# A change to a kernel

A Trainium2 kernel in raw Bass. Each change is traced through the code before it is run; then its result is given, and at the end why.

## The inputs

From the reference program:

~~~python
D_MODEL = 1024
BATCH = 1
SEQ = 256
DEPTH = 2
DEC_BATCH = 8
DEC_SEQ = 4
PAST_LEN = 1024
PAGE_SIZE = 128
N_A_LAYERS = DEPTH // 2
N_B_LAYERS = DEPTH - N_A_LAYERS
EPS = 1e-6
NEG = -1e30
CHUNK = 128
D_AV = 2 * D_MODEL
A_GROUPS = 8
A_GROUP_DIM = D_AV // A_GROUPS
HEAD_DIM = 64
WINDOWS = (128, 512, 2048)
DILATIONS = (1, 4, 16)
N_GROUPS_B = len(WINDOWS)
HPG = 4
N_HEADS_B = N_GROUPS_B * HPG
ATT_W = N_HEADS_B * HEAD_DIM
PEER_HEADS = 8
N_KEYS = 128
N_EXPERTS = N_KEYS * N_KEYS
D_QUERY = 256
D_HALF = D_QUERY // 2
PEER_TOPK = 16
PEER_BLOCK = 256
kernel_name = "yoco_gmlp_dilated_peer_step"
_drawn_inputs = setup_inputs
def setup_inputs(seed: int = 0) -> dict:
    key = jax.random.key(seed)
    ks = jax.random.split(key, 24)
    f32 = jnp.float32
    def nrm(k, shape, scale):
        return jax.random.normal(k, shape, f32) * scale
    def gain(k, shape):
        return 1.0 + 0.05 * jax.random.normal(k, shape, f32)
    lens = [min(w, PAST_LEN) for w in WINDOWS]
    return {
        'x_prompt': nrm(ks[0], (BATCH, SEQ, D_MODEL), 1.0),
        'x_sample': nrm(ks[1], (DEC_BATCH, DEC_SEQ, D_MODEL), 1.0),
        'cache_kv_w128': nrm(ks[2], (DEC_BATCH, lens[0], 2, HPG, HEAD_DIM), 1.0),
        'cache_kv_w512': nrm(ks[3], (DEC_BATCH, lens[1], 2, HPG, HEAD_DIM), 1.0),
        'cache_kv_w2048': nrm(ks[4], (DEC_BATCH, lens[2], 2, HPG, HEAD_DIM), 1.0),
        'a_norm': gain(ks[5], (N_A_LAYERS, D_MODEL)),
        'a_w_in': nrm(ks[6], (N_A_LAYERS, D_MODEL, 2 * D_AV), D_MODEL ** -0.5),
        'a_v_norm': gain(ks[7], (N_A_LAYERS, D_AV)),
        'a_w_s': nrm(ks[8], (N_A_LAYERS, A_GROUPS, CHUNK, CHUNK), 0.5 * CHUNK ** -0.5),
        'a_b_s': 1.0 + 0.1 * jax.random.normal(ks[9], (N_A_LAYERS, A_GROUPS, CHUNK), f32),
        'a_w_out': nrm(ks[10], (N_A_LAYERS, D_AV, D_MODEL), D_AV ** -0.5),
        'kv_norm': gain(ks[11], (D_MODEL,)),
        'w_kv': nrm(ks[12], (D_MODEL, 2 * ATT_W), D_MODEL ** -0.5),
        'b_norm': gain(ks[13], (N_B_LAYERS, D_MODEL)),
        'b_w_q': nrm(ks[14], (N_B_LAYERS, D_MODEL, ATT_W), D_MODEL ** -0.5),
        'b_w_o': nrm(ks[15], (N_B_LAYERS, ATT_W, D_MODEL), ATT_W ** -0.5),
        'ffn_norm': gain(ks[16], (DEPTH, D_MODEL)),
        'peer_w_q': nrm(ks[17], (DEPTH, D_MODEL, PEER_HEADS * D_QUERY), D_MODEL ** -0.5),
        'peer_sub_keys': nrm(ks[18], (DEPTH, 2, N_KEYS, D_HALF), D_HALF ** -0.5),
        'peer_u': nrm(ks[19], (DEPTH, N_EXPERTS, D_MODEL), D_MODEL ** -0.5),
        'peer_v': nrm(ks[20], (DEPTH, N_EXPERTS, D_MODEL), PEER_HEADS ** -0.5),
        'final_norm': gain(ks[21], (D_MODEL,)),
    }
def setup_inputs(seed=0):
    import zlib
    import numpy as np
    out = dict(_drawn_inputs(seed))
    spreads = {}
    factors = {'b_norm': 3.868}
    for name, (base, spread) in spreads.items():
        noise = np.random.default_rng([zlib.crc32(name.encode()), seed]).standard_normal(out[name].shape)
        drawn = base * np.exp(spread * noise) if base else spread * noise
        out[name] = __import__('jax').numpy.asarray(drawn.astype(out[name].dtype))
    for name, factor in factors.items():
        out[name] = (out[name] * factor).astype(out[name].dtype)
    return out
~~~

## The kernel

This version passes the check below. Parts that the changes do not touch are left out, as marked.

~~~python
from contextlib import ExitStack
import numpy as np
import concourse.bass as bass
from concourse import mybir
F32 = mybir.dt.float32
F16 = mybir.dt.float16
F32R = mybir.dt.float32r
U32 = mybir.dt.uint32
ACT = mybir.ActivationFunctionType
ALU = mybir.AluOpType
AXX = mybir.AxisListType.X
P = 128
# ... lines 13 to 25 left out
TOP = 16
NK = 128
NQ = 4
EQ = NK // NQ
GT = 8
NGG = T // GT
# ... lines 32 to 41 stand in the diff
RH = 2
CREDIT = 3
GATE_PARTS = 2
GATE_SCALE = 2.0 ** 14
NG, HPG, HD = 3, 4, 64
# ... lines 47 to 65 left out
HBLK = BLK // 2
HI_SLOTS = 4
HI_LEAD, LO_LEAD = 3, 2
SPLIT = 7 * EQ
SLOTS_EARLY = 2
# ... lines 71 to 83 stand in the diff
TO_ACT = [("v", 12), ("u", FC), ("s0", 9), ("U0", NK), ("kt", 4 * NB), ("s1", 9), ("U1", NK)]
TO_DVE = [("gate", FC), ("wo", DC), ("q0", HP), ("e0", 3), ("V0", NQ * DC),
          ("qb", AC), ("k", AC), ("sc", 2), ("ps", 24), ("ob", DC), ("q1", HP), ("e1", 3),
          ("V1", NQ * DC)]
MEAN_BANK = {1: 7, 2: 3, 3: 3, 4: 3, 5: 7}
def due(done, of, gates):
    _, _, per, (first, last) = gates
    return min(per, max(0, (16 * done - first * of) * per // ((last - first) * of)))
def gated_after(gates):
    out = {h: [] for h in range(EQ + 1)}
    first, per = gates[1], gates[2]
    for it in range(1 if gates == LAST_DOWN else 2):
        for s in range(128):
            for j in range(due(s, 128, gates), due(s + 1, 128, gates)):
                out[16 * it + s // 8 + 1].append(first + per * it + j)
# ... lines 99 to 107 left out
def build(nc, i, o):
    A0, D0 = starts(TO_ACT), starts(TO_DVE)
    with ExitStack() as ctx:
# ... lines 111 to 115 left out
        def place(name, shape, dt=F32):
            at = cursor["at"]
            size = int(np.prod(shape[1:])) * (2 if dt == F16 else 4)
# ... lines 119 to 136 left out
        halves, _ = place("halves", [P, 2, T], F16)
        parts, _ = place("parts", [P, GATE_PARTS, T], F16)
        iota_twice, _ = place("iota_twice", [P, NK, 2], F16)
# ... lines 140 to 143 left out
        hots, hots_at = place("hots", [P, 2304])
# ... lines 145 to 154 left out
        ps = ctx.enter_context(nc.psum_tensor("ps", [P, 8, 512], F32))
# ... lines 156 to 179 left out
        eq = big[:, EQ * T + 4096:EQ * T + 5120].bitcast(F16)
        tv = view(work, 0, HP, TOP)
        ti = work[:, 256:512].bitcast(U32).rearrange("p (a b) -> p a b", a=HP)
        tif = work[:, 512:768].bitcast(F16).rearrange("p (s c) -> p s c", s=2)
        cs = view(work, 768, PH, TOP)
        pos = work[:, 896:1024].bitcast(U32)
        pos12 = work[:, 1024:1280].bitcast(U32).rearrange("p (a b) -> p a b", a=2)
        posf = work[:, 1280:1408].bitcast(F16).rearrange("p (s n) -> p s n", s=2)
        gs = view(work, 1536, 2 * PH + SH, TOP)
        gsum = view(work, 1920, 2 * PH + SH)
# ... lines 190 to 203 stand in the diff
        av = view(mid, 0, 3, AW)
        dist = view(mid, 2304, NG, 2, 256)
        Qz = view(work, 0, AC, 544)
        Qd = view(mid, 5568, AC, 2 * NSAMP)
        hkv = view(work, 3264, DC, T)
# ... lines 209 to 234 left out
        act_full, act_free = sem("act_full"), sem("act_free")
# ... lines 236 to 256 left out
        gate_full, gate_free = sem("gate_full"), sem("gate_free")
        gates_moved = sem("gates_moved")
        gates_saved = [sem(f"gates_saved{k}") for k in range(2)]
        gates_back = [sem(f"gates_back{k}") for k in range(IN_SLOTS)]
        gates_used = sem("gates_used")
# ... lines 262 to 278 left out
        def _(sp):
            sp.dma_start(gains[:], i["gains"]).then_inc(gains_loaded, 16)
            for k in range(NX):
                piece = slice(k * DC // NX, (k + 1) * DC // NX)
                sp.dma_start(xT[:, piece, :], i["xT"][:, piece, :]).then_inc(x_loaded[k], 16)
                half = slice(k % 2 * HBLK, (k % 2 + 1) * HBLK)
                sp.dma_start(ring[:, k // 2, half], i["w_in_v"][k // 2, :, half]).then_inc(
                    landed[k // 2] if k % 2 else first_half[k // 2], 16)
            n = 0
            for name in ("w_in_v", "w_in_u", "w_out", "peer_q0", "U0", "V0", "w_q", "w_k", "w_v",
# ... lines 289 to 291 left out
                src = i[name]
                if name.startswith("U"):
                    vsrc = i["V" + name[1]]
                    per = 64 // NQ
                    order = [(src, 0), (src, per)]
                    for q in range(NQ):
                        order.append((vsrc, q * per))
                        if q + 2 < NQ:
                            order.append((src, (q + 2) * per))
                    for s, b0 in order:
                        with sp.Fori(0, per // R) as it:
# ... lines 303 to 305 left out
                        n += per
                    continue
                for b in range(src.shape[0]):
# ... lines 309 to 313 left out
                    sp.dma_start(ring[:, n % R, :], src[b]).then_inc(landed[n % R], 16)
# ... lines 315 to 320 left out
        def _(pool):
# ... lines 322 to 337 left out
            def load_cache(b, which, done):
                for g in range(NG):
                    n, s = CK[g], CS[g]
                    rows = cache[g][b].rearrange("(r s) k c -> r s k c", r=n)
                    if g < 2:
                        d = Kc[0:n, b, COFF[g]:COFF[g] + s * 256].rearrange("p (s c) -> p s c", s=s)
                        pool.dma_start(d, rows[:, 0:s, which, :]).then_inc(done, 16)
                        continue
# ... lines 346 to 366 stand in the diff
            pool.wait_ge(x_ready, 2)
            pool.memset(Qz, 0.0).then_inc(queries_cleared, 1)
            pool.memset(Qd, 0.0).then_inc(queries_cleared, 1)
            pool.memset(zeros, 0.0).then_inc(queries_cleared, 1)
            for b in range(5, NB):
# ... lines 372 to 378 left out
            for b in range(NB):
                pool.wait_ge(act_free, A0["kt"] + 4 * (b + 1))
                load_cache(b, 1, vc_loaded)
            pool.wait_ge(dve_free, D0["k"] + AC)
            pool.dma_start(o["kT"], ak).then_inc(kv_saved, 16)
# ... lines 384 to 390 stand in the diff
        @block.tensor
        def _(pe):
            state = {"block": 0, "half": 0}
            def arrived(n, i4=None, rounds=0):
                want = 16 * (n // R + 1)
                pe.wait_ge(landed[n % R], want if i4 is None else i4 * (16 * rounds) + want)
                return n % R
            def act_bank(stage, k):
                if k < 4:
                    if A0[stage] > 0:
                        pe.wait_ge(act_free, A0[stage])
                else:
                    pe.wait_ge(act_free, A0[stage] + k - 3)
# ... lines 404 to 427 left out
            def mixer_u():
                for h in range(16):
                    pe.wait_ge(elo_made, 16 + h + 1)
                    if h < 4:
                        pe.wait_ge(act_free, A0["u"] - 3 if h < 3 else A0["u"] - 2)
                    else:
                        pe.wait_ge(act_free, A0["u"] + h - 3)
# ... lines 435 to 448 left out
                    if h == GATE_LAG:
                        pe.wait_ge(v_ready, 1)
                        pe.wait_ge(ws_ready, 1)
                        pe.wait_ge(act_free, A0["u"])
# ... lines 453 to 455 left out
            def project_queries(layer):
                e0, d0 = 16 * (layer + 3), D0[f"q{layer}"]
                pe.wait_ge(act_free, A0[f"s{layer}"])
                def eight(it):
                    for h in range(8):
                        pe.wait_ge(elo_made, e0 + h + 1 if it is None else it * 8 + (e0 + h + 1))
                        pe.wait_ge(dve_free, d0 + h - 3 if it is None else it * 8 + (d0 + h - 3))
                        for c in range(DC):
                            if it is None and h == 0:
# ... lines 465 to 477 left out
                        if it is None and h == 1:
# ... lines 479 to 489 left out
            for fg in range(4):
                if fg >= 2:
                    pe.wait_ge(act_free, 3 * (fg - 1))
# ... lines 493 to 544 left out
            def peer(layer):
# ... lines 546 to 568 left out
                                rows = slice(32 * g4, 32 * g4 + 32)
                                last = pe.matmul(ps[rows, b, a * 32:(a + 1) * 32], eg[rows, m, a, 0:32],
                                                 ident[rows, rows], start=True, stop=True)
                        last.then_inc(dve_full, 1)
                def gate_groups(gates, done, of, it):
# ... lines 574 to 593 stand in the diff
                    k0 = A0[f"U{layer}"] + q * EQ
                    pe.wait_ge(act_free, A0[f"U{layer}"])
                    for j in range(EQ):
                        r = arrived(n0 + j // 2)
                        if j == EQ - SLOTS_EARLY:
                            slot_transposes()
                        pe.wait_ge(act_free, k0 + j - 3)
# ... lines 601 to 617 left out
                def up(q, gates=None):
                    h0 = state["half"]
                    k0 = A0[f"U{layer}"] + q * EQ
                    with pe.Fori(0, 2) as it:
                        for h in range(16):
                            pe.wait_ge(lo_made, it * 16 + (h0 + h + 1))
                            pe.wait_ge(act_free, it * 16 + (k0 + h - 3))
                            for c in range(DC):
# ... lines 626 to 629 left out
                                gate_groups(gates, h * DC + c, 16 * DC, it)
                    state["half"] += EQ
                    state["block"] += EQ // 2
                def down(q, gates=None):
                    h0 = state["half"]
                    k0 = D0[f"V{layer}"] + q * DC
                    c0 = (layer * NQ + q) * len(CCHUNKS)
                    def half_of_stage(it, gates):
                        for h in range(16):
                            dc = h // 4
                            if h % 4 == 0:
                                pe.wait_ge(dve_free, it * 4 + (k0 + dc - 1))
                            pe.wait_ge(lo_made, it * 16 + (h0 + h + 1))
                            for t in range(8):
                                e = (h % 4) * 8 + t
                                for k, (e0, _) in enumerate(CCHUNKS):
                                    if dc == 0 and e == e0:
                                        pe.wait_ge(C_lo_made, c0 + k + 1)
                                last = product(ps[:, 4 + dc % 2, 0:T], h, t, C_hi[:, e, :], C_lo[:, q % 2, e, :],
                                               e == 0, e == EQ - 1)
                                if e == EQ - 1:
                                    last.then_inc(dve_full, 1)
                                gate_groups(gates, h * 8 + t, 128, it)
                    if gates == LAST_DOWN:
                        half_of_stage(0, gates)
                        half_of_stage(1, None)
                    else:
                        with pe.Fori(0, 2) as it:
                            half_of_stage(it, gates)
                    state["half"] += EQ
                    state["block"] += EQ // 2
                pe.wait_ge(h_ready, (1 + 2 * layer) * DC + DC)
                up_whole(0)
# ... lines 663 to 669 stand in the diff
                down(2)
                down(3)
            peer(0)
            def turn_keys(b):
                pe.wait_ge(k_landed[b], 16 * 4)
# ... lines 675 to 685 left out
            def key_products(b):
                pe.wait_ge(act_free, A0["kt"] + 4 * (b + 1))
# ... lines 688 to 691 left out
                for g in (1, 2, 0):
                    n = CK[g] * CS[g]
                    for c in range(2):
                        dst = ps[c * 64:c * 64 + 64, 6, 0:512] if g == 1 else (
                            ps[c * 64:c * 64 + 64, 7, SC_AT[g] - 512:SC_AT[g] - 512 + n])
                        last = pe.matmul(dst, Qz[:, 2 * g + c, 64 * b:64 * b + 64],
# ... lines 698 to 763 left out
            def turned_bank():
                if turned["n"] < 2:
                    pe.wait_ge(act_free, A0["s1"])
# ... lines 767 to 770 left out
            def turn_unit(u):
                m = u % 2
                pe.wait_ge(pp_out, u + 1)
                for half in range(m + 1):
                    b = turned_bank()
                    for g in range(NG):
                        last = pe.transpose(ps[:, b, g * P:(g + 1) * P], Pps[m][:, g, half * P:(half + 1) * P], ident[:])
                    last.then_inc(turned_full, 1)
                assert turned["n"] == TURNED[u]
            def turn_samples():
                pe.wait_ge(sm_out, 1)
                for k0, k1 in ((0, 4), (4, 7)):
                    b = turned_bank()
                    for k in range(k0, k1):
                        last = pe.transpose(ps[:, b, (k - k0) * P:(k - k0 + 1) * P], Ss[:, k * P:(k + 1) * P], ident[:])
# ... lines 786 to 792 left out
            for fg in range(3):
                r = arrived(state["block"])
                for m, (t0, tn) in enumerate(TILES):
                    n = 3 * fg + m
                    if n < 2:
                        pe.wait_ge(act_free, A0["s1"])
# ... lines 799 to 813 left out
            def sample_place(half, g):
                n = half * NG + g
# ... lines 816 to 818 left out
            for half in range(2):
                for g in range(NG):
# ... lines 821 to 825 left out
                    for n, blk in enumerate(blocks):
                        for k in range(4):
                            b_ = 4 * half + k
                            at = COFF[g] + n * 256
                            last = pe.matmul(sample_place(half, g)[32 * k:32 * k + 32], PsT[:, blk, 16 * b_:16 * b_ + 32],
# ... lines 831 to 833 left out
            for u in range(8):
                h, m = u // 2, u % 2
                if u == 4:
                    pe.wait_ge(samples_moved, 1)
                    for half in range(2):
                        for g in range(NG):
                            for pr in range(2):
                                last = pe.transpose(sample_place(half, g)[:, pr * P:(pr + 1) * P],
                                                    sampled[:, half * NG + g, pr * P:(pr + 1) * P], ident[:])
# ... lines 843 to 848 left out
                for g in range(NG):
                    f0 = g * 256 + h * HD
                    for half in range(m + 1):
                        last = pe.matmul(ps[row:row + HD, u % 2, g * P:(g + 1) * P], av[:, half, f0:f0 + HD],
                                         PpT(u)[:, half * NG + g, :], start=(half == 0), stop=(half == m))
# ... lines 854 to 872 left out
        first_split_block.append(first_split_block[0] + SPLIT // 2 + 3 + 3 + 3 + 3 + 8 + EQ // 2)
        @block.scalar
        def _(act):
            def full(stage, k):
                act.wait_ge(act_full, A0[stage] + k + 1)
                return k % 4
            def norm_part(nth, e0=None):
# ... lines 880 to 885 left out
                for k in range(NX if nth < 5 else 0):
# ... lines 887 to 889 left out
                    dst = squares_in_wide if nth <= 2 else hT
                    act.activation(dst[:, piece, :], xT[:, piece, :], ACT.Square).then_inc(squares, 1)
                if e0 is not None:
# ... lines 893 to 917 left out
            for k in range(16):
# ... lines 919 to 923 left out
                if hf == 3:
# ... lines 925 to 928 left out
                    for m, (t0, tn) in enumerate(TILES):
                        act.wait_ge(act_full, 3 * fg + m + 1)
                        act.activation(v[0:tn, m, fg * 512:(fg + 1) * 512], ps[0:tn, 3 * (fg % 2) + m, :],
                                       ACT.Gelu_apprx_tanh, scale=root_cols[0:tn, m:m + 1]).then_inc(act_free, 1)
            act.wait_ge(act_free, A0["u"])
# ... lines 934 to 941 left out
            for c in range(FC):
# ... lines 943 to 947 left out
                act.wait_ge(act_full, A0["u"] + c + 1)
                act.activation(uT[:, c, :], ps[:, c % 4, 0:T], ACT.Gelu_apprx_tanh).then_inc(act_free, 1)
# ... lines 950 to 954 left out
            def peer(layer):
                e0 = 16 * (layer + 3)
                src = hT if layer == 0 else gained_in_wide
                for c in range(DC):
# ... lines 959 to 962 left out
                    act.activation(eh_hi[:, c, :], src[:, c, :], ACT.Copy).then_inc(eh_hi_made, 1)
# ... lines 964 to 969 left out
                def upper_part(k, it=None, per=16):
                    n = layer * SPLIT + k
                    bl = block0 + k // 2
                    want = 16 * (bl // R + 1)
                    act.wait_ge(landed[bl % R], want if it is None else it * (2 * per) + want)
                    if n >= HI_SLOTS or it is not None:
                        begun = n - HI_SLOTS + 2
                        act.wait_ge(halves_begun, begun if it is None else it * per + begun)
# ... lines 978 to 994 stand in the diff
                        act.activation(C_hi[:, e0:e1, :], C[:, q % 2, e0:e1, :], ACT.Copy).then_inc(C_hi_made, 1)
                def up(nth, q, split=None):
                    k0 = nth * EQ + HI_LEAD
                    u0 = A0[f"U{layer}"] + q * EQ
                    def step(h, it=None):
                        upper_part(k0 + h, it, 8)
                        act.wait_ge(act_full, u0 + h + 1 if it is None else it * 8 + (u0 + h + 1))
                        e = h if it is None else it * 8 + h
                        act.activation(C[:, q % 2, e, :], ps[:, h % 4, 0:T], ACT.Gelu_apprx_tanh).then_inc(act_free, 1)
                    if split is not None:
                        gates_applied(split)
# ... lines 1006 to 1020 stand in the diff
                        if split is not None:
                            upper_C(split, CCHUNKS[h:h + 1])
                    with act.Fori(1, EQ // 8) as it:
                        for h in range(8):
                            step(h, it)
                def down(nth, split=None):
                    k0 = nth * EQ + HI_LEAD
                    n = 0
                    if split == 0:
                        gates_applied(split)
                        upper_C(split, CCHUNKS[:4])
                        upper_part(k0)
                        upper_C(split, CCHUNKS[4:])
                        n = 1
                    if split == 3:
                        act.wait_ge(dve_full, D0[f"V{layer}"] + 3 * DC)
                        upper_C(split, CCHUNKS[6:])
                    if nth == 3:
# ... lines 1039 to 1045 stand in the diff
                        upper_part(k0 + k)
                    left = min(EQ, SPLIT - k0)
                    if nth == 5:
                        with act.Fori(1, EQ // 8 - 1) as it:
                            for k in range(8):
                                upper_part(k0 + k, it, 8)
                        for h in range(EQ - 8, EQ):
                            upper_part(k0 + h)
                            at = {29: (0, 3), 30: (3, 5), 31: (5, 6)}.get(h)
                            if at:
                                if h == 29:
                                    gates_applied(3)
                                act.wait_ge(halves_begun, layer * SPLIT + nth * EQ + h + 1)
                                upper_C(3, CCHUNKS[at[0]:at[1]])
                        return
                    with act.Fori(1, left // 8) as it:
                        for k in range(8):
                            upper_part(k0 + k, it, 8)
                    for k in range(left // 8 * 8, left):
                        upper_part(k0 + k)
                if layer == 0:
                    act.wait_ge(av_saved, 16 * 2)
                for m in range(2):
                    for g4 in range(4):
                        b = full(f"s{layer}", 4 * m + g4)
                        act.activation(S2[:, m, g4 * 512:(g4 + 1) * 512], ps[:, b, :], ACT.Copy).then_inc(act_free, 1)
                b = full(f"s{layer}", 8)
                act.activation(Ssam.rearrange("p a b -> p (a b)"), ps[:, b, :], ACT.Copy).then_inc(act_free, 1)
                act.wait_ge(h_ready, (1 + 2 * layer) * DC + DC)
                act.activation(h_hi[:], hT[:], ACT.Copy).then_inc(h_hi_made, 1)
                k0 = A0[f"U{layer}"]
                for j in range(EQ):
# ... lines 1078 to 1082 left out
                    act.wait_ge(act_full, k0 + j + 1)
                    act.activation(C[:, 0, j, :], ps[:, j % 4, 0:T], ACT.Gelu_apprx_tanh).then_inc(act_free, 1)
                up(0, 1)
                down(1, split=0)
                up(2, 2, split=1)
                down(3)
                up(4, 3, split=2)
                down(5)
                down(6, split=3)
            peer(0)
            norm_part(3)
            def move_keys(b):
                if b >= 2:
                    act.wait_ge(keys_multiplied, b - 1)
                for j in range(4):
                    bank = full("kt", 4 * b + j)
                    n = 512 if j < 3 else 256
                    act.activation(KT[:, b % 2, 512 * j:512 * j + n], ps[:, bank, 0:n], ACT.Copy).then_inc(act_free, 1)
# ... lines 1101 to 1126 left out
            def move_samples():
                act.wait_ge(pads_cleared, 2)
                for k0, k1 in ((0, 4), (4, 7)):
                    b = turned_bank()
                    for k in range(k0, k1):
                        last = act.activation(
                            PsT[:, k, 0:P].rearrange("p (b h t) -> p b t h", b=NB, h=HPG),
                            ps[:, b, (k - k0) * P:(k - k0 + 1) * P].rearrange("p (h b t) -> p b t h", h=HPG, b=NB), ACT.Copy)
# ... lines 1135 to 1142 left out
            for n in range(9):
# ... lines 1144 to 1150 left out
                if n:
                    u = n - 1
                    for half in range(u % 2 + 1):
                        b = turned_bank()
                        act.activation(PpT(u)[:, NG * half:NG * half + NG, :].rearrange("p a b -> p (a b)"),
# ... lines 1156 to 1162 left out
            for u in range(8):
# ... lines 1164 to 1166 left out
                dst = hT[row:row + HD, :, m * P:(m + 1) * P]
                for g in range(NG):
                    last = act.activation(dst[:, 2 * g + h // 2, :], ps[row:row + HD, u % 2, g * P:(g + 1) * P], ACT.Copy)
# ... lines 1170 to 1173 left out
        def _(dve):
            count = {"n": 0, "it": None, "per": 0}
            def step(ins):
                count["n"] += 1
                ins.then_inc(dstep, 1)
            def last_step():
                it = count["it"]
                dve.wait_ge(dstep, count["n"] if it is None else it * count["per"] + count["n"])
            def link(ins):
                step(ins)
# ... lines 1184 to 1195 left out
            def norm(nth, e0=None):
                if nth < 5:
                    src = squares_in_wide if nth <= 2 else hT
# ... lines 1199 to 1201 left out
                    dve.tensor_tensor(rs[:, 1, :], src[:, 0, :], src[:, 1, :], ALU.add).then_inc(squares_added, 1)
# ... lines 1203 to 1211 left out
            def early_lower_h(before, c, src=hT):
                dve.wait_ge(eh_hi_made, before + c + 1)
                dve.tensor_tensor(eh_lo[:, c, :], src[:, c, :], eh_hi[:, c, :], ALU.subtract).then_inc(eh_lo_made, 1)
# ... lines 1215 to 1236 left out
            dve.engine_nop().then_inc(gate_free, CREDIT)
            dve.engine_nop().then_inc(gates_moved, CREDIT)
# ... lines 1239 to 1271 left out
            dve.tensor_tensor(wsp, wsp, maskp.unsqueeze(1).broadcast_to((P, AG, P)), ALU.mult)
            dve.tensor_tensor(wss[0:NSAMP], wss[0:NSAMP],
                              masks[0:NSAMP].unsqueeze(1).broadcast_to((NSAMP, AG, NSAMP)), ALU.mult).then_inc(ws_ready, 1)
# ... lines 1275 to 1288 left out
            def gated(c):
                b = full("gate", c)
                g = c * P // 256
                dve.wait_ge(act_free, A0["u"] + c + 1)
                dve.tensor_tensor(ps[:, b, 0:NPROMPT].rearrange("p (m t) -> p m t", m=2),
                                  ps[:, b, 0:NPROMPT].rearrange("p (m t) -> p m t", m=2),
                                  bsp[:, g:g + 1, :].broadcast_to((P, 2, P)), ALU.add)
# ... lines 1296 to 1315 left out
            def peer(layer):
# ... lines 1317 to 1327 left out
                def top16(val, idx, src, n):
                    take_wait()
                    for a in range(n):
                        last = dve.max(val[:, a, 0:8], src[:, a, :])
                    link(last)
                    take_wait()
                    for a in range(n):
                        dve.max_index(idx[:, a, 0:8], val[:, a, 0:8], src[:, a, :])
                    for a in range(n):
                        last = dve.match_replace(src[:, a, :], val[:, a, 0:8], src[:, a, :], BIG)
                    link(last)
                    take_wait()
                    for a in range(n):
                        last = dve.max(val[:, a, 8:16], src[:, a, :])
                    link(last)
                    take_wait()
                    for a in range(n):
                        last = dve.max_index(idx[:, a, 8:16], val[:, a, 8:16], src[:, a, :])
                    return last
                def route(m, src, heads):
                    n = heads * TOP
                    link(top16(tv, ti, src, 2 * heads))
                    tv4 = tv.rearrange("p (h s) k -> p h s k", s=2)[:, 0:heads]
                    link(dve.tensor_tensor(cand[:, 0:heads].rearrange("p h (a b) -> p h a b", a=TOP),
                                           tv4[:, :, 0, :].unsqueeze(3).broadcast_to((P, heads, TOP, TOP)),
                                           tv4[:, :, 1, :].unsqueeze(2).broadcast_to((P, heads, TOP, TOP)), ALU.add))
                    link(top16(cs, pos.rearrange("p (a b) -> p a b", a=PH), cand, heads))
                    dve.tensor_tensor(gs[:, m * PH:m * PH + heads, :], cs[:, 0:heads, :],
                                      cs[:, 0:heads, 0:1].broadcast_to((P, heads, TOP)), ALU.subtract)
                    dve.tensor_scalar(pos12[:, 0, 0:n], pos[:, 0:n], 4, None, ALU.logical_shift_right)
                    link(dve.tensor_scalar(pos12[:, 1, 0:n], pos[:, 0:n], 15, None, ALU.bitwise_and))
                    half = TOP // 2
                    for s in range(2):
                        dve.tensor_copy(
                            tif[:, s, 0:2 * n].rearrange("p (j h t) -> p j h t", j=TOP, h=heads),
                            ti.rearrange("p (h s) k -> p s k h", s=2)[:, s, :, 0:heads].unsqueeze(3).broadcast_to(
                                (P, TOP, heads, 2)))
                        last = dve.tensor_copy(
                            posf[:, s, 0:n].rearrange("p (k h t) -> p k h t", k=half, h=heads),
                            pos12[:, s, 0:n].rearrange("p (h k t) -> p k h t", h=heads, k=half))
                    link(last)
                    for s in range(2):
                        link(dve.tensor_tensor(
                            eq[:, 0:TOP * n].rearrange("p (j c t) -> p j c t", j=TOP, t=2),
                            posf[:, s, 0:n].rearrange("p (c t) -> p c t", t=2).unsqueeze(1).broadcast_to((P, TOP, n // 2, 2)),
                            iota_twice[:, 0:TOP, :].unsqueeze(2).broadcast_to((P, TOP, n // 2, 2)), ALU.is_equal))
                        eq3 = eq[:, 0:TOP * n].rearrange("p (j k c) -> p j k c", j=TOP, k=half)
                        link(dve.tensor_tensor(
                            eq3, eq3,
                            tif[:, s, 0:2 * n].rearrange("p (j c) -> p j c", j=TOP).unsqueeze(2).broadcast_to(
                                (P, TOP, half, 2 * heads)), ALU.mult))
                        for k in (8, 4, 2):
                            link(dve.tensor_tensor(eq[:, 0:k * n], eq[:, 0:k * n], eq[:, k * n:2 * k * n], ALU.add))
                        link(dve.tensor_tensor(
                            eg[:, m, s, 0:n].rearrange("p (h k t) -> p k h t", h=heads, k=half),
                            eq[:, 0:n].rearrange("p (k h t) -> p k h t", k=half, h=heads),
                            eq[:, n:2 * n].rearrange("p (k h t) -> p k h t", k=half, h=heads), ALU.add))
                dve.wait_ge(act_free, A0[f"U{layer}"])
# ... lines 1386 to 1396 left out
                for m in range(3):
                    h = PH if m < 2 else SH
                    last = dve.tensor_tensor(eg[:, m, 2, 0:h * TOP].rearrange("p (h k) -> p h k", h=h),
                                             gs[:, m * PH:m * PH + h, :],
                                             grec[:, m * PH:m * PH + h].unsqueeze(2).broadcast_to((P, h, TOP)), ALU.mult)
# ... lines 1402 to 1413 left out
                dve.wait_ge(dve_free, D0[f"e{layer}"] + 3)
                dve.tensor_copy(halves[:], slots[:, 0:2, :])
                for c in range(GATE_PARTS):
                    link(dve.tensor_copy(parts[:, c, :], slots[:, 2, :]))
                    if c + 1 < GATE_PARTS:
# ... lines 1419 to 1433 stand in the diff
                    dve.tensor_tensor(hot1[:, s], iota_twice[:].unsqueeze(1).broadcast_to((P, pairs, NK, 2)),
                                      halves[:, 0, tok].rearrange("p (a t) -> p a t", t=2).unsqueeze(2).broadcast_to(
# ... lines 1436 to 1457 stand in the diff
                def lower_C(q, chunks):
                    for k in chunks:
                        e0, e1 = CCHUNKS[k]
                        dve.wait_ge(C_hi_made, (layer * NQ + q) * len(CCHUNKS) + k + 1)
                        dve.tensor_tensor(C_lo[:, q % 2, e0:e1, :], C[:, q % 2, e0:e1, :], C_hi[:, e0:e1, :],
# ... lines 1463 to 1465 left out
                    dve.wait_ge(dve_full, k + 1)
                    dve.tensor_tensor(xT[:, dc, :], xT[:, dc, :], ps[:, 4 + dc % 2, 0:T], ALU.add).then_inc(dve_free, 1)
                for nth, (kind, q, gates, lows, kept_of) in enumerate(STAGES):
                    if gates is not None:
                        made = gated_after(gates)
# ... lines 1471 to 1483 stand in the diff
                            lower_part(nth * EQ + h + LO_LEAD)
                        if lows is not None:
                            lower_C(lows[0], lows[2].get(h, []))
                        if gates is not None:
                            for j in made[h]:
                                apply_gates(gates, j)
                        if kept_of is not None:
                            for p in kept_of[1].get(h, []):
                                apply_kept(kept_of[0], p)
                        if layer == 1 and nth == len(STAGES) - 1 and h == EQ - 1:
# ... lines 1494 to 1500 left out
                        if kind == "down" and h % 4 == 3:
# ... lines 1502 to 1505 left out
                    if gates is not None:
                        for j in made[EQ]:
                            apply_gates(gates, j)
# ... lines 1509 to 1567 left out
            for n in range(2 * NG):
                half, g = n // NG, n % NG
                for pr in range(2):
                    turned = ps[:, (2, 3, 7)[n // 2], n % 2 * 256 + pr * P:n % 2 * 256 + (pr + 1) * P].rearrange(
                        "p (b r) -> p b r", b=4)
                    for j in range(2):
                        rows, at = slice(j * HD, (j + 1) * HD), NS * (2 * pr + j)
                        last = dve.tensor_copy(
                            hT[rows, 2 * g + pr, NPROMPT + 16 * half:NPROMPT + 16 * half + 16].rearrange(
# ... lines 1577 to 1645 left out
def kernel(**inputs):
# ... lines 1647 to 1650 left out
    ins = {k: nc.dram_tensor(f"in_{k}", v.shape, mybir.dt.from_np(v.dtype), kind="ExternalInput").ap()
# ... lines 1652 to 1664 left out
~~~

## The check

Each version is built for the chip and then run in the instruction-level simulator with its race detector on. The run must end, and the outputs must be finite and agree with the reference within bounds. A version can fail by a data race, a semaphore race, a deadlock, NaN or inf, wrong values, a read of memory that it has not written, or a refusal by the build. The simulator fills memory that was never written with NaN and refuses most reads of bytes that still belong to an earlier tile.

## Change 1, to the kernel above

~~~diff
--- before.py
+++ after.py
@@ -32,10 +32,9 @@
 NX = 4
 GR = NGG // 2
 FIRST = (0, 0, GR, (0, 15))
-SECOND = (1, 0, GR, (3, 15))
-LAST_UP = (2, 0, 14, (0, 15))
-LAST_DOWN = (2, 28, 8, (0, 12))
-SETS = 3
+LAST_UP = (1, 0, 14, (0, 15))
+LAST_DOWN = (1, 28, 8, (0, 12))
+SETS = 2
 NPIECES = NGG // 2
 IN_SLOTS = 4
 LEAD = 2
@@ -71,13 +70,14 @@
 GATE_LAG = 7
 CCHUNKS = [(0, 1), (1, 3), (3, 6), (6, 10), (10, 14), (14, 19), (19, 25), (25, 32)]
 STAGES = [("up", 1, FIRST, None, None),
-          ("down", 0, SECOND, (0, [0, 1, 2], {0: [3], 1: [4, 5], 2: [6], 3: [7]}), None),
+          ("down", 0, None, (0, [0, 1, 2], {0: [3], 1: [4, 5], 2: [6], 3: [7]}), (1, {4 + p: [] for p in range(NPIECES)})),
           ("up", 2, LAST_UP, (1, [], {h + 2: [h] for h in range(8)}), None),
           ("down", 1, LAST_DOWN, None, (2, {17 + p * 2 // 3: [] for p in range(NPIECES)})),
           ("up", 3, None, (2, [], {h: [h] for h in range(8)}), None),
           ("down", 2, None, (3, [], {30: [0, 1, 2], 31: [3, 4]}), (3, {2 + p: [] for p in range(NPIECES)})),
           ("down", 3, None, (3, [], {0: [5], 1: [6], 2: [7]}), None)]
 for p in range(NPIECES):
+    STAGES[1][4][1][4 + p].append(p)
     STAGES[3][4][1][17 + p * 2 // 3].append(p)
     STAGES[5][4][1][2 + p].append(p)
 BIG = -3.0e38
@@ -190,14 +190,12 @@
         grec = view(work, 1944, 2 * PH + SH)
         eg = view(work, 1968, 3, 3, P)
         hot1 = hots[:, 0:1024].bitcast(F16).rearrange("p (r a e t) -> p r a e t", r=RH, a=GT // 2, t=2)
-        hot2 = hots[:, 1024:1536].bitcast(F16).rearrange("p (r c a e t) -> p r c a e t", r=RH, c=GATE_PARTS, a=GT // 2, t=2)
-        here2 = hots[:, 1536:1664].bitcast(F16).rearrange("p (a e t) -> p a e t", a=GT // 2, t=2)
-        hot2_two = hots[:, 1024:2048].bitcast(F16).rearrange("p (r c a e t) -> p r c a e t", r=RH, c=GATE_PARTS, a=GT // 2, t=2)
-        here2_two = hots[:, 2048:2304].bitcast(F16).rearrange("p (a e t) -> p a e t", a=GT // 2, t=2)
+        hot2 = hots[:, 1024:2048].bitcast(F16).rearrange("p (r c a e t) -> p r c a e t", r=RH, c=GATE_PARTS, a=GT // 2, t=2)
+        here2 = hots[:, 2048:2304].bitcast(F16).rearrange("p (a e t) -> p a e t", a=GT // 2, t=2)
         C = view(big, 0, 2, EQ, T)
         gates_go = view(mid, 4096, 2, 2 * EQ, 2 * GT)
         gates_come = view(mid, 4096, IN_SLOTS, EQ, 2 * GT)
-        kept = nc.dram_tensor("kept_gates", (2, NPIECES, P, 2 * EQ * 2 * GT), F32, kind="Internal").ap()
+        kept = nc.dram_tensor("kept_gates", (2, 2, NPIECES, P, 2 * EQ * 2 * GT), F32, kind="Internal").ap()
         hq = view(wide, 0, DC, T)
         aq = view(mid, 3840, AC, T)
         ak = view(wide, DC * T, AC, T)
@@ -346,21 +344,25 @@
                     for odd in range(2):
                         d = Kc[odd * n:(odd + 1) * n, b, COFF[g]:COFF[g] + 512].rearrange("p (s c) -> p s c", s=2)
                         pool.dma_start(d, rows[:, odd:4:2, which, :]).then_inc(done, 16)
-            def keep_gates(layer):
+            def keep_gates(layer, s):
+                quarters = s + 1
                 for n in range(NPIECES):
-                    pool.wait_ge(gates_moved, layer * NGG + 2 * n + 2 + CREDIT)
-                    pool.dma_start(kept[layer, n], gates_go[:, n % 2].rearrange("p e t -> p (e t)")).then_inc(
+                    pool.wait_ge(gates_moved, (layer * SETS + s) * NGG + 2 * n + 2 + CREDIT)
+                    pool.dma_start(kept[layer, s, n][:, 0:quarters * EQ * 2 * GT],
+                                   gates_go[:, n % 2, 0:quarters * EQ, :].rearrange("p e t -> p (e t)")).then_inc(
                         gates_saved[n % 2], 16)
                 for k in range(2):
-                    pool.wait_ge(gates_saved[k], 16 * (layer + 1) * NPIECES // 2)
-                for n in range(2 * NPIECES):
+                    pool.wait_ge(gates_saved[k], 16 * (layer * SETS + s + 1) * NPIECES // 2)
+                for n in range(quarters * NPIECES):
                     half, p = n // NPIECES, n % NPIECES
+                    m = (3 * layer + s) * NPIECES + n
                     if n >= IN_SLOTS:
-                        pool.wait_ge(gates_used, layer * 2 * NPIECES + n - IN_SLOTS + 1)
-                    pool.dma_start(gates_come[:, n % IN_SLOTS].rearrange("p e t -> p (e t)"),
-                                   kept[layer, p][:, half * EQ * 2 * GT:(half + 1) * EQ * 2 * GT]).then_inc(
-                                       gates_back[n % IN_SLOTS], 16)
-            keep_gates(0)
+                        pool.wait_ge(gates_used, m - IN_SLOTS + 1)
+                    pool.dma_start(gates_come[:, m % IN_SLOTS].rearrange("p e t -> p (e t)"),
+                                   kept[layer, s, p][:, half * EQ * 2 * GT:(half + 1) * EQ * 2 * GT]).then_inc(
+                                       gates_back[m % IN_SLOTS], 16)
+            keep_gates(0, 0)
+            keep_gates(0, 1)
             pool.wait_ge(dve_free, D0["V0"] + 3 * DC)
             for b in range(5):
                 load_cache(b, 0, k_landed[b])
@@ -384,7 +386,8 @@
             pool.wait_ge(values_free, 9)
             pool.dma_start(o["v_prompt"], av[:, 0:2, :]).then_inc(kv_saved, 16)
             pool.dma_start(o["v_sample"], av[0:NSAMP, 2, :]).then_inc(kv_saved, 16)
-            keep_gates(1)
+            keep_gates(1, 0)
+            keep_gates(1, 1)
             pool.wait_ge(av_saved, 16 * 2)
             pool.wait_ge(kv_saved, 16 * 3)
             pool.wait_ge(out_done, 16 * NX)
@@ -574,20 +577,16 @@
                     if gates is None:
                         return
                     s, first, per, _ = gates
-                    keys = EQ if s < 2 else 2 * EQ
-                    second = hot2 if s < 2 else hot2_two
+                    keys = 2 * EQ
                     for j in range(first + due(done, of, gates), first + due(done + 1, of, gates)):
                         pe.wait_ge(hot_ready, it * per + ((layer * SETS + s) * NGG + j + 1))
-                        if s < 2:
-                            pe.wait_ge(gate_free, it * per + ((layer * 2 + s) * NGG + j - 1 + CREDIT))
-                        else:
-                            if j < 2:
-                                pe.wait_ge(gate_free, (layer * 2 + 2) * NGG + CREDIT)
-                            pe.wait_ge(gates_moved, it * per + (layer * NGG + j - 1 + CREDIT))
+                        if s == 0:
+                            pe.wait_ge(gate_free, it * per + (layer * NGG + j - 1 + CREDIT))
+                        pe.wait_ge(gates_moved, it * per + ((layer * SETS + s) * NGG + j - 1 + CREDIT))
                         for t in range(GT):
                             for c in range(GATE_PARTS):
                                 g = pe.matmul(ps[:, 6 + j % 2, t * keys:(t + 1) * keys], hot1[:, j % RH, t // 2, :, t % 2],
-                                              second[:, j % RH, c, t // 2, :, t % 2], start=(c == 0), stop=(c == GATE_PARTS - 1))
+                                              hot2[:, j % RH, c, t // 2, :, t % 2], start=(c == 0), stop=(c == GATE_PARTS - 1))
                         g.then_inc(gate_full, 1)
                 def up_whole(q):
                     n0 = state["block"]
@@ -663,7 +662,7 @@
                 pe.wait_ge(dve_free, D0[f"V{layer}"])
                 pe.wait_ge(h_lo_made, layer + 1)
                 up(1, FIRST)
-                down(0, SECOND)
+                down(0)
                 up(2, LAST_UP)
                 down(1, LAST_DOWN)
                 up(3)
@@ -978,17 +977,20 @@
                     act.activation(w_hi[:, k % HI_SLOTS, :], ring[:, bl % R, (k % 2) * HBLK:(k % 2 + 1) * HBLK],
                                    ACT.Copy).then_inc(hi_made, 1)
                 def gates_applied(q):
-                    if q < 2:
-                        act.wait_ge(gate_free, (layer * 2 + q + 1) * NGG + CREDIT)
+                    if q == 0:
+                        act.wait_ge(gate_free, (layer + 1) * NGG + CREDIT)
                     else:
-                        act.wait_ge(gates_used, (layer * 2 + q - 1) * NPIECES)
-                def gates_go_out(j):
-                    n = layer * NPIECES + j // 2
-                    act.wait_ge(gate_full, (layer * SETS + 2) * NGG + j + 1)
+                        act.wait_ge(gates_used, (3 * layer + q) * NPIECES)
+                def gates_go_out(s, j):
+                    n = (layer * SETS + s) * NPIECES + j // 2
+                    q0 = EQ * (1 - s)
+                    act.wait_ge(gate_full, (layer * SETS + s) * NGG + j + 1)
+                    if j == 0:
+                        act.wait_ge(gates_used, (3 * layer + s) * NPIECES)
                     if j % 2 == 0 and n >= 2:
                         act.wait_ge(gates_saved[n % 2], 16 * (n // 2))
-                    act.activation(gates_go[:, n % 2, :, j % 2 * GT:(j % 2 + 1) * GT],
-                                   ps[:, 6 + j % 2, :].rearrange("p (t e) -> p e t", t=GT),
+                    act.activation(gates_go[:, n % 2, 0:2 * EQ - q0, j % 2 * GT:(j % 2 + 1) * GT],
+                                   ps[:, 6 + j % 2, :].rearrange("p (t e) -> p e t", t=GT)[:, q0:2 * EQ, :],
                                    ACT.Copy, scale=1.0 / GATE_SCALE).then_inc(gates_moved, 1)
                 def upper_C(q, pieces):
                     for e0, e1 in pieces:
@@ -1006,15 +1008,16 @@
                         if split:
                             act.wait_ge(dve_full, D0[f"V{layer}"] + split * DC)
                     gates = STAGES[nth][2]
-                    if gates == LAST_UP:
+                    if gates is not None:
                         made = gated_after(gates)
                         for h in range(EQ):
                             for j in made[h]:
-                                gates_go_out(j)
+                                gates_go_out(gates[0], j)
                             step(h)
-                            upper_C(split, CCHUNKS[h:h + 1])
+                            if split is not None:
+                                upper_C(split, CCHUNKS[h:h + 1])
                         for j in made[EQ]:
-                            gates_go_out(j)
+                            gates_go_out(gates[0], j)
                         return
                     for h in range(8):
                         step(h)
@@ -1039,7 +1042,7 @@
                         made = gated_after(LAST_DOWN)
                         for h in range(EQ):
                             for j in made[h]:
-                                gates_go_out(j)
+                                gates_go_out(1, j)
                             upper_part(k0 + h)
                         return
                     for k in range(n, 8):
@@ -1419,15 +1422,14 @@
                         link(dve.tensor_tensor(slots[:, 2, :], slots[:, 2, :], parts[:, c, :], ALU.subtract))
                 def one_hot_group(gates, j):
                     q = gates[0]
-                    k0, k1 = (q * EQ, (q + 1) * EQ) if q < 2 else (2 * EQ, 4 * EQ)
-                    here, second = (here2, hot2) if q < 2 else (here2_two, hot2_two)
+                    k0, k1 = 2 * q * EQ, 2 * (q + 1) * EQ
                     s = j % RH
                     tok = slice(j * GT, (j + 1) * GT)
                     pairs = GT // 2
                     before = (layer * SETS + q) * NGG + j
                     if before:
                         dve.wait_ge(hot_ready, before)
-                    step(dve.tensor_tensor(here, iota_twice[:, k0:k1, :].unsqueeze(1).broadcast_to(
+                    step(dve.tensor_tensor(here2, iota_twice[:, k0:k1, :].unsqueeze(1).broadcast_to(
                                                (P, pairs, k1 - k0, 2)),
                                            halves[:, 1, tok].rearrange("p (a t) -> p a t", t=2).unsqueeze(2).broadcast_to(
                                                (P, pairs, k1 - k0, 2)), ALU.is_equal))
@@ -1436,22 +1438,22 @@
                                           (P, pairs, NK, 2)), ALU.is_equal)
                     last_step()
                     for c in range(GATE_PARTS):
-                        last = dve.tensor_tensor(second[:, s, c], here,
+                        last = dve.tensor_tensor(hot2[:, s, c], here2,
                                                  parts[:, c, tok].rearrange("p (a t) -> p a t", t=2).unsqueeze(2)
                                                  .broadcast_to((P, pairs, k1 - k0, 2)), ALU.mult)
                     last.then_inc(hot_ready, 1)
                 def apply_gates(gates, j):
                     q = gates[0]
                     dve.wait_ge(gate_full, (layer * SETS + q) * NGG + j + 1)
-                    if q < 2:
-                        dst = C[:, q % 2, :, j * GT:(j + 1) * GT]
-                        src = ps[:, 6 + j % 2, 0:GT * EQ].rearrange("p (t e) -> p e t", t=GT)
+                    if q == 0:
+                        dst = C[:, 0, :, j * GT:(j + 1) * GT]
+                        src = ps[:, 6 + j % 2, :].rearrange("p (t e) -> p e t", t=GT)[:, 0:EQ, :]
                         dve.scalar_tensor_tensor(out=dst, in0=src, scalar=1.0 / GATE_SCALE, in1=dst,
                                                  op0=ALU.mult, op1=ALU.mult).then_inc(gate_free, 1)
                     if j + LEAD < NGG:
                         one_hot_group(gates, j + LEAD)
                 def apply_kept(q, p):
-                    n = 2 * NPIECES * layer + (q - 2) * NPIECES + p
+                    n = (3 * layer + q - 1) * NPIECES + p
                     dve.wait_ge(gates_back[n % IN_SLOTS], 16 * (n // IN_SLOTS + 1))
                     dst = C[:, q % 2, :, 2 * p * GT:2 * (p + 1) * GT]
                     dve.tensor_tensor(dst, dst, gates_come[:, n % IN_SLOTS], ALU.mult).then_inc(gates_used, 1)
@@ -1471,13 +1473,13 @@
                         for j in range(LEAD):
                             if gates != LAST_DOWN:
                                 one_hot_group(gates, j)
-                        if gates[0] < 2:
-                            dve.wait_ge(act_free, A0[f"U{layer}"] + (gates[0] + 1) * EQ)
+                        if gates[0] == 0:
+                            dve.wait_ge(act_free, A0[f"U{layer}"] + EQ)
                     if kept_of is not None:
                         dve.wait_ge(act_free, A0[f"U{layer}"] + (kept_of[0] + 1) * EQ)
                     if lows is not None:
-                        if lows[0] < 2:
-                            dve.wait_ge(gate_free, (layer * 2 + lows[0] + 1) * NGG + CREDIT)
+                        if lows[0] == 0:
+                            dve.wait_ge(gate_free, (layer + 1) * NGG + CREDIT)
                         lower_C(lows[0], lows[1])
                     for h in range(EQ):
                         if nth * EQ + h + LO_LEAD < SPLIT:
~~~

### Trace

1. Hunks in order.
- Constants: `SECOND` goes. `LAST_UP` and `LAST_DOWN` become set 1, and `SETS` is 2.
- `STAGES[1]`: gates None, kept quarter 1, pieces at h = 4..21.
- Views: `hot2` is `hots` 1024:2048 and `here2` is 2048:2304. `kept` gains a set dimension.
- Pool: `keep_gates(layer, s)` touches `gates_moved`, `gates_saved`, `gates_used`, `gates_back`, and is called twice per layer.
- PE: `gate_groups` always uses 64 keys, in banks 6 and 7. `down(0)` has no gates.
- ACT: `gates_applied`, `gates_go_out(s, j)`, and the unrolled `up` now also for FIRST.
- DVE: `one_hot_group`, `apply_gates`, `apply_kept`, and the waits at stage starts.

2. Sizes. T = 288, NGG = 36, GR = NPIECES = 18. FIRST issues 2 x 18 = 36 groups. LAST_UP issues 28 and LAST_DOWN 8, again 36. `hot2` needs 2*2*4*64*2 = 2048 halves, which is 1024 words. `here2` needs 512 halves, which is 256 words. Both fit exactly. A gate bank takes 8*64 = 512 fp32, one whole bank. Other users of `hots` 1664:2304, and any tenant of `mid` 4096:6144 during `up(1)`, would be in omitted lines; no guess is made.

3. DRAM pieces. For s = 0, ACT writes `gates_go[:, n % 2, 0:32, ...]` from keys 32..63 (`q0` = 32). Pool stores `0:quarters * EQ * 2 * GT` = 0:512 of `kept[layer, 0, n]` and reads back 0:512 with half = 0. For s = 1, `q0` = 0, 1024 words are stored, and halves 0 and 1 are read back as quarters 2 and 3. No unwritten byte is read.

4. Piece numbers. Pool's m for layer 0 is 0..17 (s = 0) and 18..53 (s = 1); layer 1 starts at 54. `apply_kept` has n = (3*layer + q - 1)*18 + p: q = 1 gives 0..17, q = 2 gives 18..35, q = 3 gives 36..53. Middle trip m = 20: slot 0, DVE waits for 16*6 = 96, and fills 0, 4, 8, 12, 16, 20 are six. Last trip m = 107: slot 3, 16*27, the 27th fill. They agree.

5. Does a reload overwrite an unused slot? From n = 4 the wait is `gates_used >= m - 3`, so piece m-4 has been used. For n < 4 in set 1 there is no such wait, but the saves before it need `gates_moved`, and ACT's j = 0 waited for `gates_used >= (3*layer + s)*18`. That same wait covers the overlap of `gates_go` and `gates_come`. In the other direction, reloads start only after both `gates_saved` waits: 16*9 in set 0, 16*18 in set 1. Closed. At layer 0, set 0 the ACT wait is for 0, which is met at once.

6. Save slots. ACT piece n = 18 (set 1, j = 0) waits `gates_saved[0] >= 16*9`, the nine even pieces of set 0. Pool uses local n % 2, and 18 is even, so parities agree. Piece 2 waits for 16, piece 0 saved. The last piece of layer 0, n = 35, waits `gates_saved[1] >= 272`, seventeen earlier odd pieces.

7. PE guard. Set 0, j = 0 waits for 2 of the initial 3 credits. Group j = 20, reached in the second loop trip, needs `gate_free` and `gates_moved` at 22, so 19 groups (0..18) are done and bank 6 is released by both readers. Set 1, j = 0 waits `gates_moved >= 38`, group 34 moved. It lacks a `gate_free` wait: could DVE still read bank 6? DVE itself waits `gate_free >= (layer + 1) * NGG + CREDIT` before `lower_C` in stage 1, and only then makes the set 1 one-hots that raise `hot_ready`. Closed.

8. Can `up(1)` lock up? `due` for FIRST gives 1.2 groups per half, at most two. With groups j and j+1 in half h, the second needs group j-1 moved. ACT moves it no later than `made[h]`, before `step(h)`; those groups were issued in half h-1. DVE likewise applies `made[h]` after `lower_part` for h+2. ACT and DVE would finish any rest in `made[EQ]`. No cycle. The new `return` skips the Fori after 32 unrolled steps, so `act_free` still rises by 32.

9. Down 0. `apply_kept(1, p)` runs at h = 4 + p after `act_free >= U + 64`, so C[:, 1] is filled. Pool needs all 36 moves, made before ACT leaves `up`, so DVE may stall on DMA but is served. ACT's `up(2, 2, split=1)` waits `gates_used >= 18`, reached at h = 21. Split 2 waits for 36 and split 3 for 54, each matching step 4.

10. One-hot slots. Group j+2 is written after DVE has waited for `gate_full` of group j, in both sets, so slot j % 2 has been consumed. `here2` is protected by the wait on `hot_ready, before`. Closed.

11. What happens to one gate bank with two readers? Take set 0, j = 0. PE ends with `g.then_inc(gate_full, 1)`. DVE does `dve.wait_ge(gate_full, (layer * SETS + q) * NGG + j + 1)`, value 1, then reads `ps[:, 6 + j % 2, :]`, keys 0..31, on all partitions. ACT does `act.wait_ge(gate_full, (layer * SETS + s) * NGG + j + 1)`, also 1, then reads the same bank 6, keys 32..63. Is one ordered behind the other?

12. The ordering candidates. ACT's other waits are `gates_used` at 0 and, from n = 2, `gates_saved`, raised by Pool's DMA. None follows DVE's `gate_free` for this group. DVE's other waits are `act_free` at U + 32, met before the stage, and the `hot_ready` and `dstep` waits inside the one-hots. None follows `gates_moved` for this group. PE's two guards hold back only group j+2. For j = 19 in bank 7 it is the same: both are released at 20. The two reads are unordered for all 36 groups in both layers.

13. Does read against read matter? The Trainium skill's PSUM page says two engines on one bank and quadrant at once raise `PSUM_COLLISION`, ScalarE read with VectorE read included, even on disjoint columns, and that the reads mostly return wrong data. Disjoint keys therefore do not help, and both reads cover all four quadrants. Before the change each gate group had one reader: DVE for sets 0 and 1, ACT for set 2. Set 1 now has ACT alone.

14. Weighing. Counters, slots, DRAM contents and deadlock all close. The one fault is the ACT and DVE reads of banks 6 and 7 in set 0, released by the same `gate_full` value with no order between them. The lack of order is certain; whether the two reads overlap in time depends on the schedule, and a detector that ignores read against read would let the version through. The forecast is a PSUM bank conflict, first met at the early groups of `up(1, FIRST)` in layer 0.

Verdict before the run: it fails with a data race (chance of passing: 41 in 100).

### Result

The version failed with a data race.

~~~text
PsumBankConflict: PSUM bank conflict (core 0): Activation READ(ps) and the earlier DVE READ(ps) both use PSUM bank 6, partitions 0-31, and nothing orders them: the earlier instruction is DVE instruction #650 and engine Activation is only synchronized with DVE instructions through #643.
Prior Instruction I-18128 : DVE TensorScalarPtr wait:S[gate_full]>=1 out=[dt.float32@big_57_set:[[18432, 128], [288, 32], [1, 8]]] in=[dt.float32@ps_set+3072:[[4096, 128], [1, 32], [64, 8]], 0.00006103515625, dt.float32@big_57_set:[[18432, 128], [288, 32], [1, 8]]] op0=AluOpType.mult reverse0=False op1=AluOpType.mult reverse1=False apply_transpose=False is_tensor_scalar_addr=False is_scalar_tensor_tensor=True is_tensor_tensor_scan=False negate_second_output=False  update:S[gate_free]++1
Current Instruction I-14519 : ACT Activation wait:S[gates_used]>=0 out=[dt.float32@mid_55_set+4096:[[6144, 128], [16, 32], [1, 8]]] in=[dt.float32@ps_set+3104:[[4096, 128], [1, 32], [64, 8]], 0, 0.00006103515625, 0] func=ActivationFunctionType.Copy  update:S[gates_moved]++1
~~~

## Trying a fix

Steps 11 to 13 found this fault. DVE #650 is `apply_gates` for group 0, ACT I-14519 is `gates_go_out(0, 0)`; both read bank 6 behind `gate_full` 1. A repair can order the reads; ACT waiting for `gate_free` does so for all groups of set 0.

~~~diff
--- before.py
+++ after.py
@@ -986,4 +986,6 @@
                     q0 = EQ * (1 - s)
                     act.wait_ge(gate_full, (layer * SETS + s) * NGG + j + 1)
+                    if s == 0:
+                        act.wait_ge(gate_free, layer * NGG + j + 1 + CREDIT)
                     if j == 0:
                         act.wait_ge(gates_used, (3 * layer + s) * NPIECES)
~~~

DVE raises `gate_free` to `layer * NGG + j + 1 + CREDIT` after reading group j, so ACT reads second, and PE's `gates_moved` guard keeps the next DVE read of that bank behind ACT. The new risk is a cycle: DVE at h needs upper part h + 2, which ACT makes in `step(h - 1)`, before its new wait, so none is visible. A left-out tenant of `mid` or `hots` could still show a hidden fault. Chance of passing: 82 in 100.

The patched version passed the check.

The run confirms that the added `gate_free` wait orders the two reads of set 0; the patched version was not run on a chip. The patch cures the fault and gives up the overlap of the ACT and DVE reads of one group. A wait for `gates_moved` in `apply_gates` would be another place, not run. The forecast's claim that DVE at h needs upper part h + 2 rests on the left-out body of `lower_part`.

## Why change 1 failed

Two engines on one PSUM bank and 32-partition quadrant need an order, reads included: the message applies that rule. Before the change a single reader per gate group made the shared wait on PE enough. A chip would be harmed whenever the reads overlap: the Trainium skill's PSUM page reports `PSUM_COLLISION` for a ScalarE read with a VectorE read, at disjoint columns too, mostly with wrong data read.

The trace in hindsight. Steps 11 to 13 decided the case, and steps 11 and 13 and the conclusion of step 12 hold. Step 12's list of ACT's other waits is false as a full list: `step` also waits for `act_full`, `upper_part` waits for `landed` and `halves_begun`, and in layer 1 the `gates_used` wait is for 54, not 0. The `act_full` wait does not order the two reads, because PE waits for DVE's read of group j only before group j+2, and the `gates_used` wait counts pieces of layer 0 only. What raises `halves_begun` is in left-out lines; for the first group the message confirms that nothing orders the reads. Recounted, step 7's values 22 and 38, step 4's fill 27 for piece 107 and step 6's 272 hold.

The result settles step 14's doubt whether a detector counts read against read: it does. It shows one pair only, so step 12's "for all 36 groups in both layers" is not run beyond the first; the printed lines support it. Step 2 left other tenants of `hots` and `mid` to left-out lines, and step 12 did not cover waits inside the left-out `lower_part`. The patched version's pass is consistent with the counters, slots and absence of deadlock in steps 3 to 10.

To carry over. When a change gives one PSUM bank and 32-partition quadrant a second reading engine, check that one read is ordered after the other's completion, directly or through another engine: a shared wait on the producer orders neither, and disjoint columns do not help.
